# A change to a kernel

A Trainium2 kernel in Tile for eight cores. Each change is traced through the code before it is run; then its result is given, and at the end why.

## The inputs

From the reference program:

~~~python
D_MODEL = 1024
BATCH = 1
SEQ = 1024
DEPTH = 1
HEAD_DIM = 128
ATTN_GROUPS = ((128, 1), (512, 4), (2048, 16))
N_GROUPS = 3
HEADS_PER_GROUP = 4
ATTN_QKV_W = N_GROUPS * HEADS_PER_GROUP * HEAD_DIM
ATTN_OUT = HEADS_PER_GROUP * HEAD_DIM
CONV_CH = 512
CONV_WIDTH = 31
N_MEM = 256
N_XHEADS = 4
XATTN_W = N_XHEADS * HEAD_DIM
N_BRANCH = 3
D_FF = 2816
FFN_CONV_WIDTH = 3
N_BUCKETS = 32
MAX_DISTANCE = 2048
N_REL_HEADS = N_GROUPS * HEADS_PER_GROUP
RMS_EPS = 1e-6
LN_EPS = 1e-5
N_IN = 3 * ATTN_QKV_W + 2 * CONV_CH + XATTN_W + N_BRANCH * D_MODEL
IN_SPLITS = (ATTN_QKV_W, 2 * ATTN_QKV_W, 3 * ATTN_QKV_W,
             3 * ATTN_QKV_W + CONV_CH, 3 * ATTN_QKV_W + 2 * CONV_CH,
             3 * ATTN_QKV_W + 2 * CONV_CH + XATTN_W)
kernel_name = "hybrid_gated_dilated_conformer_block"
_drawn_inputs = setup_float32
def setup_float32(seed: int = 0) -> dict:
    key = jax.random.key(0)
    ks = iter(jax.random.split(key, 32))
    nrm = lambda shape, scale: scale * jax.random.normal(next(ks), shape, jnp.float32)
    L = DEPTH
    return {
        "x": nrm((BATCH, SEQ, D_MODEL), 1.0),
        "mem": nrm((BATCH, N_MEM, D_MODEL), 1.0),
        "rel_bias_table": nrm((N_BUCKETS, N_REL_HEADS), 0.2),
        "attn_norm_w": 1.0 + nrm((L, D_MODEL), 0.02),
        "w_in": nrm((L, D_MODEL, N_IN), D_MODEL ** -0.5),
        "b_gate": nrm((L, N_BRANCH * D_MODEL), 0.02),
        "q_norm_w": 1.0 + nrm((L, N_GROUPS, HEAD_DIM), 0.02),
        "k_norm_w": 1.0 + nrm((L, N_GROUPS, HEAD_DIM), 0.02),
        "w_attn_o": nrm((L, ATTN_OUT, D_MODEL), ATTN_OUT ** -0.5),
        "conv_dw_w": nrm((L, CONV_WIDTH, CONV_CH), CONV_WIDTH ** -0.5),
        "conv_dw_b": nrm((L, CONV_CH), 0.02),
        "conv_ln_w": 1.0 + nrm((L, CONV_CH), 0.02),
        "conv_ln_b": nrm((L, CONV_CH), 0.02),
        "w_conv_o": nrm((L, CONV_CH, D_MODEL), CONV_CH ** -0.5),
        "mem_norm_w": 1.0 + nrm((L, D_MODEL), 0.02),
        "w_mem_kv": nrm((L, D_MODEL, 2 * XATTN_W), D_MODEL ** -0.5),
        "xq_norm_w": 1.0 + nrm((L, HEAD_DIM), 0.02),
        "xk_norm_w": 1.0 + nrm((L, HEAD_DIM), 0.02),
        "w_cross_o": nrm((L, XATTN_W, D_MODEL), XATTN_W ** -0.5),
        "w_out": nrm((L, D_MODEL, D_MODEL), D_MODEL ** -0.5),
        "ffn_norm_w": 1.0 + nrm((L, D_MODEL), 0.02),
        "w_up": nrm((L, D_MODEL, 2 * D_FF), D_MODEL ** -0.5),
        "ffn_conv_w": nrm((L, FFN_CONV_WIDTH, 2 * D_FF), FFN_CONV_WIDTH ** -0.5),
        "ffn_conv_b": nrm((L, 2 * D_FF), 0.02),
        "w_down": nrm((L, D_FF, D_MODEL), D_FF ** -0.5),
    }
def setup_float32(seed=0):
    import zlib
    import numpy as np
    out = dict(_drawn_inputs(seed))
    spreads = {}
    factors = {'rel_bias_table': 4.21,
     'attn_norm_w': 6.904,
     'b_gate': 8.0,
     'q_norm_w': 8.0,
     'k_norm_w': 8.0,
     'conv_dw_b': 22.068,
     'conv_ln_w': 33.485,
     'conv_ln_b': 35.491,
     'mem_norm_w': 8.0,
     'xq_norm_w': 8.0,
     'xk_norm_w': 8.0,
     'ffn_norm_w': 15.25,
     'ffn_conv_b': 15.006}
    for name, (base, spread) in spreads.items():
        noise = np.random.default_rng([zlib.crc32(name.encode()), seed]).standard_normal(out[name].shape)
        drawn = base * np.exp(spread * noise) if base else spread * noise
        out[name] = __import__('jax').numpy.asarray(drawn.astype(out[name].dtype))
    for name, factor in factors.items():
        out[name] = (out[name] * factor).astype(out[name].dtype)
    return out
def setup_inputs():
    return {k: jnp.asarray(v).astype(jnp.bfloat16) for k, v in setup_float32(0).items()}
~~~

## The kernel

This version passes the check below.

~~~python
import math
import ml_dtypes
import numpy as np
import concourse.bass as bass
import concourse.tile as tile
from concourse import mybir
BF = mybir.dt.bfloat16
F32 = mybir.dt.float32
ACT = mybir.ActivationFunctionType
ALU = mybir.AluOpType
AX = mybir.AxisListType
NEG = -1e30
L0, L1, L2 = 383, 511, 639
LT = 2 * L0 + L1 + L2
def input_shard_spec():
    return {}
def _bucket(dist):
    d = np.maximum(dist.astype(np.float32), np.float32(1.0))
    large = 16 + (np.log(d / np.float32(16)) / np.float32(math.log(2048 / 16)) * np.float32(16)).astype(np.int32)
    large = np.minimum(large, 31)
    return np.where(dist < 16, dist, large)
def _tables():
    oh = np.zeros((2, 33, LT), np.float32)
    for p in range(2):
        col = 0
        lines = (
            (L0, 255, lambda d: 2 * d, 1),
            (L0, 255, lambda d: 2 * d + 2 * p - 1, 1),
            (L1, 383, lambda d: d // 2 if d % 2 == 0 else -1, 4),
            (L2, 511, lambda d: d // 8 if d % 8 == 0 else -1, 16),
        )
        for n, off, step, dil in lines:
            for i in range(n):
                s = step(off - i)
                if 0 <= s <= 128:
                    oh[p, int(_bucket(np.array(s * dil))), col + i] = 1
                else:
                    oh[p, 32, col + i] = 1
            col += n
    sel = np.zeros((2, 31, 2, 16, 2), np.float32)
    for p in range(2):
        for dl in range(16):
            taps = {(0, 0): 2 * dl, (0, 1): 2 * dl + 1 - 2 * p, (1, 0): 2 * dl + 2 * p - 1, (1, 1): 2 * dl}
            for (fi, fo), s in taps.items():
                if 0 <= s <= 30:
                    sel[p, 30 - s, fi, dl, fo] = 0.5
    d1 = np.zeros((128, 64), np.float32)
    d1[np.arange(128), np.arange(128) % 64] = 1
    hm = np.ones((8, 128), np.float32)
    hm[0] = 0
    b = ml_dtypes.bfloat16
    return oh.astype(b), sel.reshape(2, 31, 64).astype(b), d1.astype(b), np.eye(128).astype(b), hm
def kernel(tc, ins, outs):
    nc = tc.nc
    oh_np, sel_np, d1_np, id_np, hm_np = _tables()
    oh_d = nc.inline_tensor(oh_np, name="t_oh")
    sel_d = nc.inline_tensor(sel_np, name="t_sel")
    d1_d = nc.inline_tensor(d1_np, name="t_d1")
    id_d = nc.inline_tensor(id_np, name="t_id")
    hm_d = nc.inline_tensor(hm_np, name="t_hm")
    extd = nc.dram_tensor("ext_skew", [128, LT], BF)
    out = outs[0]
    sy, ac, gp, ve, pe = nc.sync, nc.scalar, nc.gpsimd, nc.vector, nc.tensor
    pid = nc.sync.partition_id()
    par = sy.snap(pid % 2)
    npar = sy.snap(1 - par)
    h128 = sy.snap((pid // 2) * 128)
    ch0 = sy.snap(pid * 64)
    t0 = sy.snap(pid * 128)
    thalo = sy.snap((pid * 128 + 1022) % 1024)
    hidx = sy.snap(pid // 2)
    x = ins["x"][0]
    w_in = ins["w_in"][0].rearrange("(k p) c -> p k c", p=128)
    w_mem = ins["w_mem_kv"][0].rearrange("(k p) c -> p k c", p=128)
    w_up = ins["w_up"][0].rearrange("(k p) (two c) -> p k two c", p=128, two=2)
    w_dn = ins["w_down"][0].rearrange("(k p) c -> p k c", p=128)
    xr = x.rearrange("(i two) d -> two i d", two=2)
    from contextlib import ExitStack
    es = ExitStack()
    with es:
        cst = es.enter_context(tc.sbuf_pool(name="cst", bufs=1))
        ring = es.enter_context(tc.sbuf_pool(name="ring", bufs=10))
        tmp = es.enter_context(tc.sbuf_pool(name="tmp", bufs=2))
        ps = es.enter_context(tc.psum_pool(name="ps", bufs=5))
        psc = es.enter_context(tc.psum_pool(name="psc", bufs=1))
        s1_stack = ExitStack()
        s1 = s1_stack.enter_context(tc.sbuf_pool(name="s1", bufs=1))
        def mm_ps(name):
            return ps.tile([128, 512], F32, name=name, tag="mm")
        def tr_ps(name):
            return ps.tile([128, 1024], BF, name=name, tag="mm")
        def wslot(shape, name):
            return ring.tile(shape, BF, name=name, tag="w")
        es.enter_context(tc.manual_schedule(engines={mybir.EngineType.Activation, mybir.EngineType.SP, mybir.EngineType.PE}))
        r128 = lambda a: a.rearrange("(c p) -> c p", p=128)
        ident = cst.tile([128, 128], BF, name="ident")
        ac.preload_act_table_set("natural_log_exp_and_others")
        ac.dma_start(out=ident[:], in_=id_d[:, :])
        vw1 = cst.tile([8, 128], BF, name="vw1")
        ac.dma_start(out=vw1[:], in_=r128(ins["attn_norm_w"][0]))
        vw = cst.tile([16, 128], BF, name="vw")
        gp.dma_start(out=vw[0:3, :], in_=ins["q_norm_w"][0])
        gp.dma_start(out=vw[3:6, :], in_=ins["k_norm_w"][0])
        gp.dma_start(out=vw[6:7, :], in_=ins["xq_norm_w"][:, :])
        gp.dma_start(out=vw[7:8, :], in_=ins["xk_norm_w"][:, :])
        gp.dma_start(out=vw[8:16, :], in_=r128(ins["mem_norm_w"][0]))
        va = cst.tile([65, 128], BF, name="va")
        ve.memset(va[:], 0.0)
        def vrow(eng, r, n, src):
            eng.dma_start(out=va[r:r + n, :], in_=src)
        xo = wslot([128, 4, 1024], "xo")
        xq = wslot([128, 4, 1024], "xq")
        for k in range(4):
            sy.dma_start(out=xo[:, k, :], in_=xr[bass.ds(par, 1), k * 128:(k + 1) * 128, :].rearrange("o p d -> (o p) d"))
        wq = wslot([128, 3, 8, 128], "wq")
        wk = wslot([128, 3, 8, 128], "wk")
        wv = wslot([128, 8, 3, 128], "wv")
        for g in range(3):
            sy.dma_start(out=wq[:, g], in_=w_in[:, :, bass.ds(h128 + g * 512, 128)])
        for k in range(4):
            sy.dma_start(out=xq[:, k, :], in_=xr[bass.ds(npar, 1), k * 128:(k + 1) * 128, :].rearrange("o p d -> (o p) d"))
        for g in range(3):
            sy.dma_start(out=wk[:, g], in_=w_in[:, :, bass.ds(h128 + 1536 + g * 512, 128)])
        wzx = wslot([128, 8, 5, 64], "wzx")
        wz, wx = wzx[:, :, 0:3, :], wzx[:, :, 3:5, :]
        mx = wslot([128, 4, 1024], "mx")
        memx, xm = mx[:, 0:2, :], mx[:, 2, :]
        wm = wslot([128, 2, 8, 128], "wm")
        for t in range(2):
            sy.dma_start(out=mx[:, t, :], in_=ins["mem"][0, t * 128:(t + 1) * 128, :])
        sy.dma_start(out=wm[:, 0], in_=w_mem[:, :, bass.ds(h128, 128)])
        sy.dma_start(out=wzx[:, :, 3:5, :].rearrange("p k a c -> p k (a c)"), in_=w_in[:, :, bass.ds(h128 + 5632, 128)])
        for g in range(3):
            sy.dma_start(out=wv[:, :, g, :], in_=w_in[:, :, bass.ds(h128 + 3072 + g * 512, 128)])
        sy.dma_start(out=wm[:, 1], in_=w_mem[:, :, bass.ds(h128 + 512, 128)])
        sy.dma_start(out=wzx[:, :, 0, :], in_=w_in[:, :, bass.ds(ch0 + 4608, 64)])
        sy.dma_start(out=wzx[:, :, 1, :], in_=w_in[:, :, bass.ds(ch0 + 5120, 64)])
        gp.tensor_copy(wzx[:, :, 2, :], wzx[:, :, 0, :])
        tabc = s1.tile([32, 3], BF, name="tabc")
        with nc.allow_non_contiguous_dma(reason="three bias columns"):
            sy.dma_start(out=tabc[:, :], in_=ins["rel_bias_table"][:, :].rearrange("b (g f) -> f b g", g=3)[bass.ds(hidx, 1)].rearrange("o b g -> (o b) g"))
        oh = s1.tile([33, LT], BF, name="oh")
        sy.dma_start(out=oh[:], in_=oh_d[bass.ds(par, 1), :, :].rearrange("o p l -> (o p) l"))
        sel = s1.tile([31, 64], BF, name="sel")
        sy.dma_start(out=sel[:], in_=sel_d[bass.ds(par, 1), :, :].rearrange("o p l -> (o p) l"))
        cw = s1.tile([31, 64], BF, name="cw")
        sy.dma_start(out=cw[:], in_=ins["conv_dw_w"][0][:, bass.ds(ch0, 64)])
        for e in range(2):
            sy.dma_start(out=va[64:65, e * 64:(e + 1) * 64], in_=ins["conv_dw_b"][:, bass.ds(ch0, 64)])
        hm = cst.tile([128, 1], F32, name="hm")
        with nc.allow_non_contiguous_dma(reason="one mask column"):
            sy.dma_start(out=hm[:], in_=hm_d[bass.ds(pid, 1), :].rearrange("o p -> p o"))
        xh = cst.tile([2, 1024], BF, name="xh")
        for e in range(2):
            sy.dma_start(out=mx[e * 64:(e + 1) * 64, 2, :], in_=x[bass.ds(t0, 128), :].rearrange("(i two) d -> two i d", two=2)[e])
        sy.dma_start(out=xh[:], in_=x[bass.ds(thalo, 2), :])
        d1 = s1.tile([128, 64], BF, name="d1")
        vrow(gp, 24, 24, r128(ins["b_gate"][0]))
        gp.dma_start(out=d1[:], in_=d1_d[:, :])
        vrow(gp, 0, 8, r128(ins["ffn_norm_w"][0]))
        vrow(gp, 48, 4, r128(ins["conv_ln_w"][0]))
        vrow(gp, 52, 4, r128(ins["conv_ln_b"][0]))
        vb = cst.tile([88, 2, 128], BF, name="vb")
        fw = ins["ffn_conv_w"][0].rearrange("k (c p) -> k c p", p=128)
        wg, wo, wout = [], [], []
        for c in range(6):
            t = wslot([128, 8, 512], f"wg{c}")
            o = 6144 + 1024 * (c % 3) + 512 * (c // 3)
            sy.dma_start(out=t[:], in_=w_in[:, :, o:o + 512])
            wg.append(t)
        for nm in ("w_attn_o", "w_cross_o", "w_conv_o"):
            t = wslot([128, 4, 1024], nm)
            sy.dma_start(out=t[:], in_=ins[nm][0].rearrange("(k p) c -> p k c", p=128))
            wo.append(t)
        for c in range(2):
            t = wslot([128, 8, 512], f"wout{c}")
            sy.dma_start(out=t[:], in_=ins["w_out"][0].rearrange("(k p) c -> p k c", p=128)[:, :, c * 512:(c + 1) * 512])
            wout.append(t)
        gp.dma_start(out=vb[0:44, 0, :], in_=fw[0])
        gp.dma_start(out=vb[44:88, 0, :], in_=fw[1])
        gp.dma_start(out=vb[0:44, 1, :], in_=fw[2])
        gp.dma_start(out=vb[44:88, 1, :], in_=r128(ins["ffn_conv_b"][0]))
        ones = {}
        for nm, v in (("o128", 1 / 128), ("o512", 1 / 512), ("o1024", 1 / 1024)):
            t = cst.tile([128, 128], BF, name=nm)
            ve.memset(t[:], v)
            ones[nm] = t
        vec = cst.tile([128, 65], F32, name="vec")
        vbT = cst.tile([128, 176], F32, name="vbT")
        wnT = cst.tile([128, 8], F32, name="wnT")
        vwT = cst.tile([128, 16], F32, name="vwT")
        pt = tr_ps("vw1_ps")
        pe.transpose(pt[:, 0:8], vw1[:], ident[0:8, 0:8])
        ve.tensor_copy(wnT[:], pt[:, 0:8])
        def small_vecs():
            pt = tr_ps("vw_ps")
            pe.transpose(pt[:, 0:16], vw[:], ident[0:16, 0:16])
            ve.tensor_copy(vwT[:], pt[:, 0:16])
            ve.tensor_scalar_mul(vwT[:, 0:3], vwT[:, 0:3], 128.0 ** -0.5)
            ve.tensor_scalar_mul(vwT[:, 6:7], vwT[:, 6:7], 128.0 ** -0.5)
        xT = s1.tile([128, 8, 1024], BF, name="xT")
        memT = s1.tile([128, 8, 256], BF, name="memT")
        eps6 = cst.tile([128, 1], F32, name="eps6")
        ve.memset(eps6[:], 1e-6)
        eps5 = cst.tile([128, 1], F32, name="eps5")
        ve.memset(eps5[:], 1e-5)
        def x_stats(src, ntile, nm):
            ss = s1.tile([128, ntile], F32, name="ss" + nm)
            dg = s1.tile([128, ntile, 128], BF, name="dg" + nm)
            for k in range(ntile):
                if k % 2 == 0:
                    junk = tmp.tile([128, 1024], BF, name=f"junk{nm}{k}", tag="junk", bufs=1)
                    ac.activation(junk[:], src[:, k, :], ACT.Square, scale=1.0 / 32, accum_out=ss[:, k:k + 1])
                else:
                    bn = tmp.tile([128, 2, 6], F32, name=f"bn{nm}{k}", tag="bn")
                    mv = tmp.tile([128, 2], F32, name=f"mv{nm}{k}", tag="bmv")
                    for c in range(2):
                        ve.bn_stats(bn[:, c, :], src[:, k, c * 512:(c + 1) * 512])
                    ve.bn_aggr(mv[:], bn[:].rearrange("p a b -> p (a b)"))
                    ve.scalar_tensor_tensor(ss[:, k:k + 1], mv[:, 0:1], mv[:, 0:1], mv[:, 1:2], ALU.mult, ALU.add)
                if k % 2:
                    c = ss[:, k - 1:k + 1]
                    ac.activation(c, c, ACT.Ln, bias=eps6[:])
                    ac.activation(c, c, ACT.Exp, scale=-0.5)
                    for t in (k - 1, k):
                        ve.tensor_scalar_mul(dg[:, t, :], ident[:], ss[:, t:t + 1])
            return dg
        def x_trans(src, dg, t0, nt, dstT, wT, wcol, col0, nm):
            per = 4 // nt
            for kb in range(0, 8, per):
                pt = mm_ps(f"xt_{nm}{kb}")
                for kk in range(per):
                    for t in range(nt):
                        pe.matmul(pt[:, (kk * nt + t) * 128:(kk * nt + t + 1) * 128], rhs=dg[:, t0 + t, :],
                                  lhsT=src[:, t0 + t, (kb + kk) * 128:(kb + kk + 1) * 128], start=True, stop=True)
                for kk in range(per):
                    o = dstT[:, kb + kk, col0:col0 + nt * 128]
                    i = pt[:, kk * nt * 128:(kk + 1) * nt * 128]
                    w = wT[:, wcol + kb + kk:wcol + kb + kk + 1]
                    if (kb + kk) % 2:
                        ac.activation(o, i, ACT.Copy, scale=w)
                    else:
                        ve.tensor_scalar_mul(o, i, w)
        dgo = x_stats(xo, 4, "o")
        x_trans(xo, dgo, 0, 2, xT, wnT, 0, 0, "o0")
        x_trans(xo, dgo, 2, 2, xT, wnT, 0, 256, "o1")
        def proj(lhs_of_k, col0, n, name, rhs=None):
            p_ = mm_ps(name)
            r = xT if rhs is None else rhs
            for k in range(8):
                pe.matmul(p_[:, 0:n], lhsT=lhs_of_k(k), rhs=r[:, k, col0:col0 + n], start=(k == 0), stop=(k == 7))
            return p_
        pq = []
        def flush(n=0):
            while len(pq) > n:
                pq.pop(0)()
        def qknorm(p_, n, wc, dst, name):
            sq = tmp.tile([128, 512], BF, name="sq" + name, tag="sq")
            ac.activation(sq[:, 0:n], p_[:, 0:n], ACT.Square)
            def rest():
                ms = mm_ps("ms" + name)
                pe.matmul(ms[:, 0:n], lhsT=ones["o128"][:], rhs=sq[:, 0:n], start=True, stop=True)
                rs = tmp.tile([128, 512], F32, name="rstd" + name, tag="rstd")
                ac.activation(rs[:, 0:n], ms[:, 0:n], ACT.Ln, bias=eps6[:])
                ac.activation(rs[:, 0:n], rs[:, 0:n], ACT.Exp, scale=-0.5)
                ve.scalar_tensor_tensor(dst, p_[:, 0:n], vwT[:, wc:wc + 1], rs[:, 0:n], ALU.mult, ALU.mult)
            pq.append(rest)
            flush(1)
        QT = [s1.tile([128, 512], BF, name=f"QT{g}") for g in range(3)]
        KT = [None, s1.tile([128, 512], BF, name="KT1"), s1.tile([128, 512], BF, name="KT2")]
        K0T = s1.tile([128, 2, 512], BF, name="K0T")
        def kproj(g, f, dst):
            p_ = proj(lambda k: wk[:, g, k, :], 512 * f, 512, f"k{g}{f}")
            qknorm(p_, 512, 3 + g, dst, f"k{g}{f}")
        for g in range(3):
            p_ = proj(lambda k: wq[:, g, k, :], 0, 512, f"q{g}")
            qknorm(p_, 512, g, QT[g][:], f"q{g}")
            if g == 0:
                small_vecs()
                dgq = x_stats(xq, 4, "q")
        kproj(0, 0, K0T[:, 0, :])
        x_trans(xq, dgq, 0, 4, xT, wnT, 0, 512, "q")
        kproj(1, 0, KT[1][:])
        kproj(2, 0, KT[2][:])
        dgm = x_stats(memx, 2, "m")
        kproj(0, 1, K0T[:, 1, :])
        p_ = proj(lambda k: wx[:, k].rearrange("p a c -> p (a c)"), 0, 512, "xq")
        XQT = s1.tile([128, 512], BF, name="XQT")
        qknorm(p_, 512, 6, XQT[:], "xq")
        tab33 = s1.tile([33, 3, 128], BF, name="tab33")
        ve.memset(tab33[32:33, :, :], NEG)
        ve.tensor_copy(tab33[0:32, :, :], tabc[:, :].unsqueeze(2).to_broadcast([32, 3, 128]))
        ext = s1.tile([128, LT], BF, name="ext")
        col = 0
        for n, g in ((L0, 0), (L0, 0), (L1, 1), (512, 2), (L2 - 512, 2)):
            pb = mm_ps(f"ext{col}")
            pe.matmul(pb[:, 0:n], lhsT=tab33[:, g, :], rhs=oh[:, col:col + n], start=True, stop=True)
            ve.tensor_copy(ext[:, col:col + n], pb[:, 0:n])
            col += n
        gp.dma_start(out=extd[:, :], in_=ext[:])
        bias = s1.tile([128, 1408], BF, name="bias")
        def skew(off, dims):
            return bass.AP(extd, off, [[LT - 1, 128]] + dims)
        for f in range(2):
            gp.dma_start(out=bias[:, 256 * f:256 * f + 256], in_=skew(f * L0 + 255 - 128, [[1, 256]]))
        gp.dma_start(out=bias[:, 512:896], in_=skew(2 * L0 + 383 - 256, [[1, 384]]))
        gp.dma_start(out=bias[:, 896:1408], in_=skew(2 * L0 + L1 + 511 - 384, [[1, 512]]))
        x_trans(memx, dgm, 0, 2, memT, vwT, 8, 0, "m")
        p_ = proj(lambda k: wm[:, 0, k, :], 0, 256, "mk", rhs=memT)
        mKT = s1.tile([128, 256], BF, name="mKT")
        qknorm(p_, 256, 7, mKT[:], "mk")
        VO = s1.tile([128, 4, 3, 128], BF, name="VO")
        VX = s1.tile([128, 4, 128], BF, name="VX")
        mV = s1.tile([128, 2, 128], BF, name="mV")
        def v_own(t):
            p_ = mm_ps(f"vo{t}")
            for k in range(8):
                pe.matmul(p_[:, 0:384], lhsT=xT[:, k, t * 128:(t + 1) * 128],
                          rhs=wv[:, k, :, :].rearrange("p a b -> p (a b)"), start=(k == 0), stop=(k == 7))
            ve.tensor_copy(VO[:, t].rearrange("p a b -> p (a b)"), p_[:, 0:384])
        def v_oth():
            p_ = mm_ps("vx")
            for t in range(4):
                for k in range(8):
                    pe.matmul(p_[:, t * 128:(t + 1) * 128], lhsT=xT[:, k, 512 + t * 128:512 + (t + 1) * 128],
                              rhs=wv[:, k, 0, :], start=(k == 0), stop=(k == 7))
            ve.tensor_copy(VX[:].rearrange("p a b -> p (a b)"), p_[:])
        def v_mem():
            p_ = mm_ps("mv")
            for t in range(2):
                for k in range(8):
                    pe.matmul(p_[:, t * 128:(t + 1) * 128], lhsT=memT[:, k, t * 128:(t + 1) * 128], rhs=wm[:, 1, k, :],
                              start=(k == 0), stop=(k == 7))
            ve.tensor_copy(mV[:].rearrange("p a b -> p (a b)"), p_[:, 0:256])
        pt = tr_ps("va_ps")
        pe.transpose(pt[:, 0:65], va[:], ident[0:65, 0:65])
        ve.tensor_copy(vec[:], pt[:, 0:65])
        ve.tensor_scalar_mul(vec[:, 24:48], vec[:, 24:48], 0.5)
        pw = mm_ps("wtab")
        for f in range(2):
            pe.matmul(pw[64 * f:64 * f + 64, 0:32], lhsT=cw[:], rhs=sel[:, 32 * f:32 * f + 32], start=True, stop=True)
        wt = s1.tile([128, 32], BF, name="wt")
        ve.tensor_copy(wt[:], pw[:, 0:32])
        A = s1.tile([128, 32, 64], BF, name="A")
        gp.tensor_tensor(A[:], d1[:].unsqueeze(1).to_broadcast([128, 32, 64]),
                         wt[:].unsqueeze(2).to_broadcast([128, 32, 64]), ALU.mult)
        upad = s1.tile([128, 528], BF, name="upad")
        ve.memset(upad[:, 0:16], 0.0)
        th = s1.tile([128, 512], BF, name="th")
        def zc(f):
            p_ = proj(lambda k: wz[:, k, f:f + 2, :].rearrange("p a c -> p (a c)"), 512 * f, 512, f"zc{f}")
            go, vo = (64, 0) if f == 0 else (0, 64)
            ac.activation(th[vo:vo + 64, :], p_[go:go + 64, :], ACT.Tanh, scale=0.5)
            ve.scalar_tensor_tensor(upad[vo:vo + 64, 16:528], th[vo:vo + 64, :], 1.0, p_[vo:vo + 64, :], ALU.add, ALU.mult)
        v_own(0)
        flush()
        ac.preload_act_table_set("exp_and_others")
        src = cst.tile([128, 8, 3, 65], BF, name="a2a_src")
        recv = cst.tile([128, 8, 3, 65], BF, name="a2a_dst")
        gp.memset(src[:, 0, :, 0], 0.0)
        f130 = lambda a: a.rearrange("p e i -> p (e i)")
        xTm = cst.tile([128, 8, 2, 65], BF, name="xTm")
        xrT = cst.tile([128, 8, 2, 65], BF, name="xrT")
        vpid = ve.partition_id()
        voff = ve.snap((vpid // 2) * 128 + (vpid % 2) * 64)
        vhal = ve.snap((vpid * 64 + 511) % 512)
        for e in range(2):
            base = ve.snap((vpid + e) % 2 * 512)
            ve.tensor_copy(xTm[:, :, e, 1:65], xT[:, :, bass.ds(ve.snap(base + voff), 64)])
            ve.tensor_copy(xTm[:, :, e, 0:1], xT[:, :, bass.ds(ve.snap(base + vhal), 1)])
        pt = tr_ps("mt")
        ph = tr_ps("mh")
        for k in range(8):
            pe.transpose(pt[:, k * 128:(k + 1) * 128], xm[:, k * 128:(k + 1) * 128], ident[:])
        for k in range(8):
            pe.transpose(ph[:, 2 * k:2 * k + 2], xh[:, k * 128:(k + 1) * 128], ident[0:2, 0:2])
        ve.tensor_copy(xrT[:, :, :, 1:65], pt[:].rearrange("p (k e i) -> p k e i", k=8, e=2))
        ve.tensor_copy(xrT[:, :, :, 0], ph[:, 0:16].rearrange("p (k e) -> p k e", k=8))
        G = cst.tile([128, 8, 3, 130], BF, name="G")
        def gate(m):
            p_ = mm_ps(f"g{m}")
            for b in range(3):
                w = wg[(m // 4) * 3 + b]
                for k in range(8):
                    pe.matmul(p_[:, b * 130:(b + 1) * 130], lhsT=w[:, k, (m % 4) * 128:(m % 4 + 1) * 128],
                              rhs=f130(xTm[:, k]), start=(k == 0), stop=(k == 7))
            for b in range(3):
                ac.activation(G[:, m, b, :], p_[:, b * 130:(b + 1) * 130], ACT.Tanh,
                              bias=vec[:, 24 + b * 8 + m:25 + b * 8 + m], scale=0.5)
        def softmax(sc, n, name):
            nm = tmp.tile([128, 1], F32, name="nm" + name, tag="nm", bufs=4)
            ve.tensor_reduce(nm[:], sc, AX.X, ALU.max, negate=True)
            P = tmp.tile([128, 1408 if n > 256 else 256], BF, name="P" + name, tag="P" + name[0], bufs=2)
            l = tmp.tile([128, 1], F32, name="l" + name, tag="l", bufs=4)
            ac.activation(P[:, 0:n], sc, ACT.Exp, bias=nm[:], accum_out=l[:])
            ve.reciprocal(l[:], l[:])
            ve.tensor_scalar_mul(P[:, 0:n], P[:, 0:n], l[:])
            return P
        def p_trans(P, n, vt, dst, name):
            PT = tmp.tile([128, 1408 if n > 256 else 256], BF, name="PT" + name, tag="PT" + name[0], bufs=2)
            nt = n // 128
            for c in range(0, nt, 8):
                m = min(8, nt - c)
                pt = tr_ps(f"pt{name}{c}")
                for i in range(m):
                    pe.transpose(pt[:, i * 128:(i + 1) * 128], P[:, (c + i) * 128:(c + i + 1) * 128], ident[:])
                hs = (m // 2) * 128
                if hs:
                    ac.activation(PT[:, c * 128:c * 128 + hs], pt[:, 0:hs], ACT.Copy)
                ve.tensor_copy(PT[:, c * 128 + hs:(c + m) * 128], pt[:, hs:m * 128])
            return PT, nt, vt, dst, name
        def pv(PT, nt, vt, dst, name):
            po = mm_ps("po" + name)
            for i in range(nt):
                pe.matmul(po[:, 0:128], lhsT=vt(i), rhs=PT[:, i * 128:(i + 1) * 128], start=(i == 0), stop=(i == nt - 1))
            ve.tensor_copy(dst, po[:, 0:128].rearrange("p (a b) -> p a b", a=2))
        def scores(k):
            sc = psc.tile([128, 1536], F32, name=f"sc{k}", tag="sc")
            segs = []
            n0, n1, n2 = min(k, 1) + 1, min(k, 2) + 1, k + 1
            for f in range(2):
                for d in range(n0):
                    segs.append((-f, 256 * f + (2 - n0 + d) * 128, k - n0 + 1 + d))
            for d in range(n1):
                segs.append((1, 512 + (3 - n1 + d) * 128, k - n1 + 1 + d))
            for d in range(n2):
                segs.append((2, 896 + (4 - n2 + d) * 128, d))
            runs = []
            for i, (g, bc, kt) in enumerate(segs):
                if runs and runs[-1][0] == g and i % 4 != 0:
                    runs[-1][4] += 1
                else:
                    runs.append([g, bc, kt, i, 1])
            opened = set()
            for g, bc, kt, i, m in runs:
                o = sc[:, i * 128:(i + m) * 128]
                if g <= 0:
                    kr = K0T[:, -g, kt * 128:(kt + m) * 128]
                else:
                    kr = KT[g][:, kt * 128:(kt + m) * 128]
                pe.matmul(o, lhsT=QT[max(g, 0)][:, k * 128:(k + 1) * 128], rhs=kr, start=True, stop=False)
                pe.matmul(o, lhsT=ident[:], rhs=bias[:, bc:bc + m * 128], start=False, stop=True)
            nseg = len(segs)
            def vt(i, segs=segs):
                g, _, kt = segs[i]
                return VX[:, kt, :] if g < 0 else VO[:, kt, g, :]
            n = nseg * 128
            return (softmax(sc[:, 0:n], n, f"a{k}"), n, vt, src[:, 2 * k:2 * k + 2, 0, 1:65], f"a{k}")
        def xscores(k):
            sc = mm_ps(f"xs{k}")
            pe.matmul(sc[:, 0:256], lhsT=XQT[:, k * 128:(k + 1) * 128], rhs=mKT[:], start=True, stop=True)
            return (softmax(sc[:, 0:256], 256, f"x{k}"), 256, lambda i: mV[:, i, :], src[:, 2 * k:2 * k + 2, 1, 1:65], f"x{k}")
        def conv_mm():
            p_ = mm_ps("conv")
            for dl in range(16):
                pe.matmul(p_[:], lhsT=A[:, 2 * dl:2 * dl + 2, :].rearrange("p a c -> p (a c)"),
                          rhs=upad[:, 16 - dl:528 - dl], start=(dl == 0), stop=(dl == 15))
            ve.tensor_scalar_add(src[:, :, 2, 1:65], p_[:].rearrange("p (a b) -> p a b", a=8), vec[:, 64:65])
        items = [(fn, k) for k in range(4) for fn in (scores, xscores)]
        st, tt = {}, {}
        st[0] = items[0][0](0)
        st[1] = items[1][0](0)
        v_oth()
        v_mem()
        v_own(1)
        fill = {1: lambda: (zc(0), zc(1)), 3: lambda: (v_own(2), conv_mm()), 5: lambda: (v_own(3), gate(0))}
        for i in range(9):
            if i < 8:
                tt[i] = p_trans(*st[i])
            if i + 2 < 8:
                fn, k = items[i + 2]
                st[i + 2] = fn(k)
            if i in fill:
                fill[i]()
            if i:
                pv(*tt[i - 1])
        ve.tensor_copy(src[:, 1:8, :, 0], src[:, 0:7, :, 64])
        groups = [list(range(8))]
        with tc.collective(replica_groups=groups, shared_outs=[recv[:]], sems=1) as cc:
            (rsem,) = cc.sems
            inc = cc.remote_dma_broadcast_einops(
                recv[:].rearrange("p r s c -> p r (s c)"), src[:].rearrange("p r s c -> p r (s c)"),
                remote_sem=rsem, rearrange="R p S c -> S p R c")
            cc.wait_inc(rsem, inc, acquire=[recv[:]])
        s1_stack.close()
        ring2 = es.enter_context(tc.sbuf_pool(name="ring2", bufs=7))
        wu, wd = [], []
        nslot = [0]
        def wslot2(shape, name):
            nslot[0] += 1
            if nslot[0] <= 2 or nslot[0] > 9:
                return wslot(shape, name)
            return ring2.tile(shape, BF, name=name, tag="w2")
        for c in range(11):
            t = wslot2([128, 8, 2, 256], f"wu{c}")
            for e in range(2):
                sy.dma_start(out=t[:, :, e, :], in_=w_up[:, :, e, c * 256:(c + 1) * 256])
            wu.append(t)
            if c % 2 == 1 or c == 10:
                n = 4 if c < 10 else 2
                t = wslot2([128, 4, 1024], f"wd{c // 2}")
                sy.dma_start(out=t[:, 0:n, :], in_=w_dn[:, 4 * (c // 2):4 * (c // 2) + n, :])
                wd.append(t)
        pt = tr_ps("vb_ps")
        for c in range(2):
            pe.transpose(pt[:, c * 88:(c + 1) * 88], vb[:, c, :], ident[0:88, 0:88])
        ve.tensor_copy(vbT[:], pt[:, 0:176])
        for m in range(1, 8):
            gate(m)
        U = cst.tile([128, 4, 2, 65], BF, name="U")
        rv = recv[:].rearrange("p (a two) s c -> p a two s c", two=2)
        ve.tensor_copy(U[0:64, :, 0, :], rv[0:64, :, 0, 2, :])
        ve.tensor_copy(U[0:64, :, 1, :], rv[64:128, :, 0, 2, :])
        ve.tensor_copy(U[64:128, :, 1, :], rv[0:64, :, 1, 2, :])
        ve.tensor_copy(U[64:128, :, 0, :], rv[64:128, :, 1, 2, :])
        pst = mm_ps("ln")
        for a in range(4):
            pe.matmul(pst[:, 0:130], lhsT=ones["o512"][:], rhs=f130(U[:, a]), start=(a == 0), stop=(a == 3))
        Uc = cst.tile([128, 4, 130], BF, name="Uc")
        ve.tensor_tensor(Uc[:], U[:].rearrange("p a e i -> p a (e i)"),
                         pst[:, 0:130].unsqueeze(1).to_broadcast([128, 4, 130]), ALU.subtract)
        ac.preload_act_table_set("natural_log_exp_and_others")
        Us = cst.tile([128, 4, 130], BF, name="Us")
        ve.tensor_mul(Us[:], Uc[:], Uc[:])
        def ln_var():
            pst2 = mm_ps("ln2")
            for a in range(4):
                pe.matmul(pst2[:, 0:130], lhsT=ones["o512"][:], rhs=Us[:, a], start=(a == 0), stop=(a == 3))
            rln = cst.tile([128, 130], F32, name="rln")
            ac.activation(rln[:], pst2[:, 0:130], ACT.Ln, bias=eps5[:])
            ac.activation(rln[:], rln[:], ACT.Exp, scale=-0.5)
            ac.preload_act_table_set("silu_and_others")
            ve.tensor_tensor(Uc[:], Uc[:], rln[:].unsqueeze(1).to_broadcast([128, 4, 130]), ALU.mult)
            for a in range(4):
                ac.activation(Us[:, a], Uc[:, a], ACT.Silu, bias=vec[:, 52 + a:53 + a], scale=vec[:, 48 + a:49 + a])
            ac.preload_act_table_set("natural_log_exp_and_others")
        mg = cst.tile([128, 8, 130], BF, name="mg")
        yps = {}
        def y_ac(m):
            yps[m] = p_ = mm_ps(f"y{m}")
            cs = slice(m * 128, (m + 1) * 128)
            for b, sec in ((0, 0), (2, 1)):
                for a in range(4):
                    pe.matmul(p_[:, b * 130:(b + 1) * 130].rearrange("p (e i) -> p e i", e=2), lhsT=wo[sec][:, a, cs],
                              rhs=recv[:, 2 * a:2 * a + 2, sec, :], start=(a == 0), stop=(a == 3))
        def y_u(m):
            p_ = yps[m]
            cs = slice(m * 128, (m + 1) * 128)
            for a in range(4):
                pe.matmul(p_[:, 130:260], lhsT=wo[2][:, a, cs], rhs=Us[:, a], start=(a == 0), stop=(a == 3))
            t = tmp.tile([128, 3, 130], BF, name=f"mgt{m}", tag="mgt")
            ve.scalar_tensor_tensor(t[:].rearrange("p a b -> p (a b)"), G[:, m].rearrange("p a b -> p (a b)"), 1.0,
                                    p_[:, 0:390], ALU.add, ALU.mult)
            ve.tensor_add(t[:, 0], t[:, 0], t[:, 1])
            ve.tensor_add(mg[:, m], t[:, 0], t[:, 2])
        for m in range(2):
            y_ac(m)
        ln_var()
        for m in range(2, 4):
            y_ac(m)
        for m in range(8):
            if m >= 4:
                y_ac(m)
            y_u(m)
        hT = cst.tile([128, 8, 130], BF, name="hT")
        hsq = cst.tile([128, 8, 130], BF, name="hsq")
        pss = mm_ps("hss")
        for m in range(8):
            p_ = mm_ps(f"h{m}")
            for k in range(8):
                pe.matmul(p_[:, 0:130], lhsT=wout[m // 4][:, k, (m % 4) * 128:(m % 4 + 1) * 128], rhs=mg[:, k],
                          start=(k == 0), stop=(k == 7))
            ve.scalar_tensor_tensor(hT[:, m], p_[:, 0:130], 0.5, f130(xrT[:, m]), ALU.mult, ALU.add)
            ac.activation(hsq[:, m], hT[:, m], ACT.Square)
            if m == 0:
                hw = cst.tile([128, 8, 130], BF, name="hw")
            gp.tensor_scalar_mul(hw[:, m], hT[:, m], vec[:, m:m + 1])
            pq.append(lambda m=m: pe.matmul(pss[:, 0:130], lhsT=ones["o1024"][:], rhs=hsq[:, m], start=(m == 0), stop=(m == 7)))
            flush(1)
        flush()
        rh = cst.tile([128, 130], F32, name="rh")
        ac.activation(rh[:], pss[:, 0:130], ACT.Ln, bias=eps6[:])
        ac.activation(rh[:], rh[:], ACT.Exp, scale=-0.5)
        ac.preload_act_table_set("silu_and_others")
        rh3 = rh[:].rearrange("p (e i) -> p e i", e=2)
        ve.tensor_scalar_mul(rh3[:, :, 0], rh3[:, :, 0], hm[:])
        hn = cst.tile([128, 8, 2, 65], BF, name="hn")
        for m in range(8):
            ve.scalar_tensor_tensor(f130(hn[:, m]), hT[:, m], vec[:, m:m + 1], rh[:], ALU.mult, ALU.mult)
        gT = cst.tile([128, 22, 128], BF, name="gT")
        acc = psc.tile([128, 1024], F32, name="acc", tag="sc")
        hv = hT[:].rearrange("p m (e i) -> p m e i", e=2)
        hmain = cst.tile([128, 8, 2, 64], BF, name="hmain")
        ve.tensor_copy(hmain[:], hv[:, :, :, 1:65])
        def up_tile(i):
            p_ = mm_ps(f"up{i}")
            w = wu[i // 2]
            cs = slice((i % 2) * 128, (i % 2) * 128 + 128)
            for e in range(2):
                for k in range(8):
                    pe.matmul(p_[:, e * 130:(e + 1) * 130], lhsT=w[:, k, e, cs], rhs=(hw[:, k] if i < 2 else f130(hn[:, k])),
                              start=(k == 0), stop=(k == 7))
            ub = tmp.tile([128, 2, 2, 65], BF, name=f"ub{i}", tag="ub", bufs=3)
            if i < 2:
                ve.tensor_tensor(ub[:].rearrange("p a e i -> p a (e i)"), p_[:, 0:260].rearrange("p (a c) -> p a c", a=2),
                                 rh[:].unsqueeze(1).to_broadcast([128, 2, 130]), ALU.mult)
            else:
                ac.activation(ub[:].rearrange("p a e i -> p (a e i)"), p_[:, 0:260], ACT.Copy)
            cv = []
            for e in range(2):
                c = e * 22 + i
                u = ub[:, e]
                t = tmp.tile([128, 2, 64], BF, name=f"cv{i}{e}", tag=f"cv{e}", bufs=3)
                up2 = u if i < 2 else p_[:, e * 130:(e + 1) * 130].rearrange("p (e i) -> p e i", e=2)
                ac.activation(t[:], up2[:, :, 1:65], ACT.Identity,
                              bias=vbT[:, 132 + c:133 + c], scale=vbT[:, 88 + c:89 + c])
                odd = u[:, 1, 0:64]
                swap = bass.AP(odd.tensor, odd.offset, [list(odd.ap[0]), [-64, 2], [1, 64]])
                ve.scalar_tensor_tensor(t[:], swap, vbT[:, 44 + c:45 + c], t[:], ALU.mult, ALU.add)
                ve.scalar_tensor_tensor(t[:], u[:, :, 0:64], vbT[:, c:c + 1], t[:], ALU.mult, ALU.add)
                cv.append(t)
            return cv
        def glu(i, cv):
            ac.activation(cv[1][:], cv[1][:], ACT.Silu)
            ve.tensor_mul(gT[:, i, :].rearrange("p (e i) -> p e i", e=2), cv[0][:], cv[1][:])
        def down(i):
            for n in range(2):
                pe.matmul(acc[:, n * 512:(n + 1) * 512], lhsT=gT[:, i, :], rhs=wd[i // 4][:, i % 4, n * 512:(n + 1) * 512],
                          start=(i == 0), stop=(i == 21), skip_group_check=True)
        prev = None
        for i in range(22):
            cv = up_tile(i)
            if prev is not None:
                glu(i - 1, prev)
            prev = cv
            if i >= 3:
                down(i - 3)
        glu(21, prev)
        for i in (19, 20):
            down(i)
        for m in range(8):
            pe.matmul(acc[:, m * 128:(m + 1) * 128], lhsT=hmain[:, m].rearrange("p e i -> p (e i)"), rhs=ident[:],
                      start=False, stop=False, skip_group_check=True)
        down(21)
        res = cst.tile([128, 1024], BF, name="res")
        ve.tensor_copy(res[:, 0:512], acc[:, 0:512])
        ac.activation(res[:, 512:1024], acc[:, 512:1024], ACT.Copy)
        ov = out[0].rearrange("(r i two) d -> two i r d", r=8, two=2)
        for c in range(2):
            every = wslot([128, 8, 512], f"every{c}")
            with tc.collective(replica_groups=groups, shared_outs=[every[:]], sems=1) as cc:
                (rsem,) = cc.sems
                inc = cc.remote_dma_broadcast_einops(every[:], res[:, c * 512:(c + 1) * 512], remote_sem=rsem,
                                                     repeat="R p f -> S p R f")
                cc.wait_inc(rsem, inc, acquire=[every[:]])
            for e in range(2):
                (sy if e == 0 else ac).dma_start(out=ov[e][:, :, c * 512:(c + 1) * 512], in_=every[64 * e:64 * e + 64, :, :])
~~~

## The check

Each version is built for the chip and then run in the instruction-level simulator with its race detector on. The run must end, and the outputs must be finite and agree with the reference within bounds. A version can fail by a data race, a semaphore race, a deadlock, NaN or inf, wrong values, a read of memory that it has not written, or a refusal by the build. The simulator fills memory that was never written with NaN and refuses most reads of bytes that still belong to an earlier tile. Tile gives a tile its slot at its first write; tiles of one tag take their slots in the order in which the code first writes them, while other ready work may be reordered; a deadlock over slots is found when the kernel is built.

## Change 1, to the kernel above

~~~diff
--- before.py
+++ after.py
@@ -4,6 +4,7 @@
 import concourse.bass as bass
 import concourse.tile as tile
 from concourse import mybir
+from concourse.libnrt import PhysicalAddress, get_dma_mask_from_physical, logical_to_physical_core_id
 BF = mybir.dt.bfloat16
 F32 = mybir.dt.float32
 ACT = mybir.ActivationFunctionType
@@ -112,6 +113,11 @@
         xq = wslot([128, 4, 1024], "xq")
         for k in range(4):
             sy.dma_start(out=xo[:, k, :], in_=xr[bass.ds(par, 1), k * 128:(k + 1) * 128, :].rearrange("o p d -> (o p) d"))
+        tabc = s1.tile([32, 3], BF, name="tabc")
+        with nc.allow_non_contiguous_dma(reason="three bias columns"):
+            sy.dma_start(out=tabc[:, :], in_=ins["rel_bias_table"][:, :].rearrange("b (g f) -> f b g", g=3)[bass.ds(hidx, 1)].rearrange("o b g -> (o b) g"))
+        oh = s1.tile([33, LT], BF, name="oh")
+        sy.dma_start(out=oh[:], in_=oh_d[bass.ds(par, 1), :, :].rearrange("o p l -> (o p) l"))
         wq = wslot([128, 3, 8, 128], "wq")
         wk = wslot([128, 3, 8, 128], "wk")
         wv = wslot([128, 8, 3, 128], "wv")
@@ -136,11 +142,6 @@
         sy.dma_start(out=wzx[:, :, 0, :], in_=w_in[:, :, bass.ds(ch0 + 4608, 64)])
         sy.dma_start(out=wzx[:, :, 1, :], in_=w_in[:, :, bass.ds(ch0 + 5120, 64)])
         gp.tensor_copy(wzx[:, :, 2, :], wzx[:, :, 0, :])
-        tabc = s1.tile([32, 3], BF, name="tabc")
-        with nc.allow_non_contiguous_dma(reason="three bias columns"):
-            sy.dma_start(out=tabc[:, :], in_=ins["rel_bias_table"][:, :].rearrange("b (g f) -> f b g", g=3)[bass.ds(hidx, 1)].rearrange("o b g -> (o b) g"))
-        oh = s1.tile([33, LT], BF, name="oh")
-        sy.dma_start(out=oh[:], in_=oh_d[bass.ds(par, 1), :, :].rearrange("o p l -> (o p) l"))
         sel = s1.tile([31, 64], BF, name="sel")
         sy.dma_start(out=sel[:], in_=sel_d[bass.ds(par, 1), :, :].rearrange("o p l -> (o p) l"))
         cw = s1.tile([31, 64], BF, name="cw")
@@ -272,21 +273,6 @@
         def kproj(g, f, dst):
             p_ = proj(lambda k: wk[:, g, k, :], 512 * f, 512, f"k{g}{f}")
             qknorm(p_, 512, 3 + g, dst, f"k{g}{f}")
-        for g in range(3):
-            p_ = proj(lambda k: wq[:, g, k, :], 0, 512, f"q{g}")
-            qknorm(p_, 512, g, QT[g][:], f"q{g}")
-            if g == 0:
-                small_vecs()
-                dgq = x_stats(xq, 4, "q")
-        kproj(0, 0, K0T[:, 0, :])
-        x_trans(xq, dgq, 0, 4, xT, wnT, 0, 512, "q")
-        kproj(1, 0, KT[1][:])
-        kproj(2, 0, KT[2][:])
-        dgm = x_stats(memx, 2, "m")
-        kproj(0, 1, K0T[:, 1, :])
-        p_ = proj(lambda k: wx[:, k].rearrange("p a c -> p (a c)"), 0, 512, "xq")
-        XQT = s1.tile([128, 512], BF, name="XQT")
-        qknorm(p_, 512, 6, XQT[:], "xq")
         tab33 = s1.tile([33, 3, 128], BF, name="tab33")
         ve.memset(tab33[32:33, :, :], NEG)
         ve.tensor_copy(tab33[0:32, :, :], tabc[:, :].unsqueeze(2).to_broadcast([32, 3, 128]))
@@ -305,6 +291,21 @@
             gp.dma_start(out=bias[:, 256 * f:256 * f + 256], in_=skew(f * L0 + 255 - 128, [[1, 256]]))
         gp.dma_start(out=bias[:, 512:896], in_=skew(2 * L0 + 383 - 256, [[1, 384]]))
         gp.dma_start(out=bias[:, 896:1408], in_=skew(2 * L0 + L1 + 511 - 384, [[1, 512]]))
+        for g in range(3):
+            p_ = proj(lambda k: wq[:, g, k, :], 0, 512, f"q{g}")
+            qknorm(p_, 512, g, QT[g][:], f"q{g}")
+            if g == 0:
+                small_vecs()
+                dgq = x_stats(xq, 4, "q")
+        kproj(0, 0, K0T[:, 0, :])
+        x_trans(xq, dgq, 0, 4, xT, wnT, 0, 512, "q")
+        kproj(1, 0, KT[1][:])
+        kproj(2, 0, KT[2][:])
+        dgm = x_stats(memx, 2, "m")
+        kproj(0, 1, K0T[:, 1, :])
+        p_ = proj(lambda k: wx[:, k].rearrange("p a c -> p (a c)"), 0, 512, "xq")
+        XQT = s1.tile([128, 512], BF, name="XQT")
+        qknorm(p_, 512, 6, XQT[:], "xq")
         x_trans(memx, dgm, 0, 2, memT, vwT, 8, 0, "m")
         p_ = proj(lambda k: wm[:, 0, k, :], 0, 256, "mk", rhs=memT)
         mKT = s1.tile([128, 256], BF, name="mKT")
@@ -588,7 +589,7 @@
         for m in range(8):
             ve.scalar_tensor_tensor(f130(hn[:, m]), hT[:, m], vec[:, m:m + 1], rh[:], ALU.mult, ALU.mult)
         gT = cst.tile([128, 22, 128], BF, name="gT")
-        acc = psc.tile([128, 1024], F32, name="acc", tag="sc")
+        acc = psc.tile([128, 1536], F32, name="acc", tag="sc")
         hv = hT[:].rearrange("p m (e i) -> p m e i", e=2)
         hmain = cst.tile([128, 8, 2, 64], BF, name="hmain")
         ve.tensor_copy(hmain[:], hv[:, :, :, 1:65])
@@ -623,10 +624,17 @@
         def glu(i, cv):
             ac.activation(cv[1][:], cv[1][:], ACT.Silu)
             ve.tensor_mul(gT[:, i, :].rearrange("p (e i) -> p e i", e=2), cv[0][:], cv[1][:])
-        def down(i):
-            for n in range(2):
-                pe.matmul(acc[:, n * 512:(n + 1) * 512], lhsT=gT[:, i, :], rhs=wd[i // 4][:, i % 4, n * 512:(n + 1) * 512],
-                          start=(i == 0), stop=(i == 21), skip_group_check=True)
+        pieces = ((0, 512, 0), (512, 256, 512), (768, 256, 1024))
+        def down(i, n):
+            c0, w, b0 = pieces[n]
+            pe.matmul(acc[:, b0:b0 + w], lhsT=gT[:, i, :], rhs=wd[i // 4][:, i % 4, c0:c0 + w],
+                      start=(i == 0), stop=False, skip_group_check=True)
+        def resid(n):
+            c0, w, b0 = pieces[n]
+            for m in range(c0 // 128, (c0 + w) // 128):
+                o = b0 + m * 128 - c0
+                pe.matmul(acc[:, o:o + 128], lhsT=hmain[:, m].rearrange("p e i -> p (e i)"), rhs=ident[:],
+                          start=False, stop=True, skip_group_check=True)
         prev = None
         for i in range(22):
             cv = up_tile(i)
@@ -634,24 +642,40 @@
                 glu(i - 1, prev)
             prev = cv
             if i >= 3:
-                down(i - 3)
+                down(i - 3, 0)
         glu(21, prev)
-        for i in (19, 20):
-            down(i)
-        for m in range(8):
-            pe.matmul(acc[:, m * 128:(m + 1) * 128], lhsT=hmain[:, m].rearrange("p e i -> p (e i)"), rhs=ident[:],
-                      start=False, stop=False, skip_group_check=True)
-        down(21)
-        res = cst.tile([128, 1024], BF, name="res")
-        ve.tensor_copy(res[:, 0:512], acc[:, 0:512])
-        ac.activation(res[:, 512:1024], acc[:, 512:1024], ACT.Copy)
+        for i in range(5):
+            down(i, 1)
+        for i in (19, 20, 21):
+            down(i, 0)
+        resid(0)
+        for i in range(5, 22):
+            down(i, 1)
+        resid(1)
+        for i in range(22):
+            down(i, 2)
+        resid(2)
         ov = out[0].rearrange("(r i two) d -> two i r d", r=8, two=2)
-        for c in range(2):
-            every = wslot([128, 8, 512], f"every{c}")
-            with tc.collective(replica_groups=groups, shared_outs=[every[:]], sems=1) as cc:
-                (rsem,) = cc.sems
-                inc = cc.remote_dma_broadcast_einops(every[:], res[:, c * 512:(c + 1) * 512], remote_sem=rsem,
-                                                     repeat="R p f -> S p R f")
-                cc.wait_inc(rsem, inc, acquire=[every[:]])
-            for e in range(2):
-                (sy if e == 0 else ac).dma_start(out=ov[e][:, :, c * 512:(c + 1) * 512], in_=every[64 * e:64 * e + 64, :, :])
+        evs = [wslot([128, 8, w], f"every{c}") for c, (_, w, _) in enumerate(pieces)]
+        with tc.collective(replica_groups=groups, shared_outs=[e[:] for e in evs], sems=3) as cc:
+            for c, (c0, w, b0) in enumerate(pieces):
+                res = cst.tile([128, w], BF, name=f"res{c}")
+                ve.tensor_copy(res[:, 0:w // 2], acc[:, b0:b0 + w // 2])
+                ac.activation(res[:, w // 2:w], acc[:, b0 + w // 2:b0 + w], ACT.Copy)
+                ve.tensor_copy(evs[c][:, 0, :], res[:])
+                for arm in tc.SwitchCoreId([mybir.EngineType.Pool], n=512):
+                    rank = arm.logical % 8
+                    base = arm.logical - rank
+                    def phys(r):
+                        return logical_to_physical_core_id(base + r, arm.node_id_4)
+                    if rank:
+                        pa = PhysicalAddress.from_phys(phys(0), node_id=arm.node_id_4)
+                        cc.remote_dma(evs[c][:, rank, :], res[:], remote_sem=cc.sems[c], pid=pa.pnc, routing_id=pa.rid,
+                                      dma_engine_mask=get_dma_mask_from_physical(phys(rank), phys(0)))
+                    else:
+                        if c == 0:
+                            cc.wait_entry_barrier(synchronizes=[e[:] for e in evs])
+                        n = sum(bin(get_dma_mask_from_physical(phys(r), phys(0))).count("1") for r in range(1, 8))
+                        cc.wait_inc(cc.sems[c], n, acquire=[evs[c][:]])
+                for e in range(2):
+                    (sy if e == 0 else ac).dma_start(out=ov[e][:, :, c0:c0 + w], in_=evs[c][64 * e:64 * e + 64, :, :])
~~~

### Trace

1. Hunks in order.
 - A `libnrt` import is added.
 - The `tabc` and `oh` loads move ahead of `wq` on the SP queue. The tiles stay in `s1`.
 - The tab33/ext/extd/bias block moves before the Q/K projections. It uses PSUM tag `mm`, DRAM `extd`, and the VectorE, PE and GpSimd queues.
 - `acc` grows from 1024 to 1536 fp32 under tag `sc`.
 - `down(i, n)` and `resid(n)` work in `pieces` (0,512,0), (512,256,512), (768,256,1024).
 - The tail order changes: piece 0 streams, pieces 1 and 2 run afterwards.
 - Two broadcasts become one collective with three semaphores, three `evs` tiles in tag `w`, and three `res` tiles. Sends go only to rank 0, and the output stores sit inside the loop.

2. Moved loads. Who writes `tabc` and `oh` before their first reads? The two `sy.dma_start` lines, now after the four `xo` loads. `hidx` and `par` are snapped at the top. `tab33` is written by `memset` on row 32 and by the copy on rows 0 to 31, so all 33 rows exist before the `ext` matmul. Columns run 383+383+511+512+127 = 1916 = LT. Closed.

3. Moved block and PSUM slots. Tag `mm` has 5 slots. The five `pb` tiles come after the `x_trans` tiles of `xo`, and each is released by `ve.tensor_copy(ext[:, col:col + n], pb[:, 0:n])`. Could PE stall on a later instruction of its own? The `ext` matmuls need only `tab33` and `oh`, neither of which depends on a projection. The pending list `pq` is empty there; formerly one `rest` was held across this block. At the new seam, `qknorm` of `xq` leaves one `rest` holding its PSUM tile, and `x_trans(memx, ...)` follows with four tiles (per = 2). Each of those frees when its copies finish, independently of `rest`. The `mk` projection then takes a slot, and `flush(1)` emits the held `rest`. No cycle appears.

4. `extd` order. The write `gp.dma_start(out=extd[:, :], ...)` and the `skew` reads keep their text order and their queue. The Trainium skill states that DMAs on one queue are not ordered by completion, so the order rests on the dependency tracked through the `extd` handle. Both sides still name it. The readers of `bias` in `scores` stay later.

5. `acc` banks. 1536 × 4 = 6144 B is 3 banks, equal to the `sc` tile. With 5 `mm` banks the sum is 8. Piece 0 fills bank 0, piece 1 occupies columns 512..767 in bank 1, and piece 2 occupies 1024..1279 in bank 2. Does one group's `start` clear another's bits? The Trainium skill says `first_mm` clears the 2 KiB bank on the written quadrants. Each piece has its own bank, and `start=(i == 0)` occurs once per piece. Closed.

6. Trips of `down`. Piece 0: the loop gives i = 0 (at i=3) to 18 (at i=21), then 19, 20, 21, making 22. Piece 1: 0..4, then 5..21, making 22. Piece 2: 0..21. For i=21, `wd[5][:, 1, c0:c0+w]` lies in the two loaded rows. `resid(0)` covers m=0..3 at 0..511, `resid(1)` covers m=4,5 at 512 and 640, and `resid(2)` covers m=6,7 at 1024 and 1152. Every column receives its residual with `stop=True`, accumulated on set bits. Values agree with the old sum.

7. Evacuation. VectorE and ScalarE now read halves of one bank, for example 0..255 and 256..511 of bank 0. The Trainium skill makes two engines reading one bank at once a collision. Tile serialises same-bank accesses of one tensor on two engines, so the two copies are ordered. Bank 2, which PE fills, is a different bank. `res` sizes are 1024+512+512 = 2048 B, the old total.

8. Ring slots. Before `evs`, tag `w` has 8+6+3+2 = 19 tiles, then wu0, wu1 and eight from wu6 to wd5, giving 29. The three `evs` need three of ten slots. wu0, wu1 and wu6 end with up tiles 3 and 13, before any `evs` write. The copies into `evs` come in order c=0,1,2. No slot cycle.

9. Queue cycle. ScalarE's order is the `res0` copy, the c=0 store, then the `res1` copy. On core 0 that store follows `cc.wait_inc(cc.sems[0], ...)` on Pool. Does it need anything a sender cannot yet give? A sender's first send needs at least its own `res0` and core 0's entry. Core 0 passes `wait_entry_barrier` before waiting for the arrivals. The sender's own c=0 store does not gate its c=0 send. Each `sems[c]` is separate, so c=1 arrivals cannot fill c=0. The count is the sum of mask bits over r=1..7, for each r the mask given to that sender. How `remote_dma` counts is unseen.

10. Local row. `ve.tensor_copy(evs[c][:, 0, :], res[:])` writes rank 0's row, and remote sends write rows 1..7, disjoint. `acquire=[evs[c][:]]` precedes the store on core 0. All eight rows are present there.

11. What do cores 1..7 store? They write only row 0 with their own `res`, and the store reads rows 0..7. Rows 1..7 hold what the slot held. Likely `ve.tensor_copy(evs[c][:, 0, :], ...)` is the first write, so it gives the whole slot to `evs` on every core. The older bytes are finite weights, hence no NaN. If ownership is judged byte by byte, or if every core's output is compared, this fails. The printed lines do not say which core's output is compared. Only rank 0 holds a full result.

12. Stores. `ov[e][:, :, c0:c0 + w]` is [64, 8, w], matching `evs[c][64 * e:64 * e + 64, :, :]`. The pieces tile 0..1023. Legal.

13. Weighing. Arithmetic, banks, slots and core 0's handshake close. The riskiest access is the store of rows 1..7 on cores 1..7. What bears on it is the first write handing over the slot, together with core 0's full acquire, and this closes it only if the full result is taken from core 0. The forecast is a narrow pass, with an unwritten read as the main alternative.

Verdict before the run: it passes the check (chance of passing: 55 in 100).

### Result

The version read memory that it had not written, or went out of bounds.

~~~text
concourse.bass_interp.WorkerFailure: Worker process crashed during simulation: 2 (exit code 1), 3 (exit code 1)
Worker 2 raised RuntimeError: Attempt to read data for sbuf tensor every0_2329 (id: 245) accessed memory that's potentially conflicting with
- wu0_1079 (line 94, id: 142)
(The other workers' errors are in this exception's `raised`, and on stderr.)
~~~

## Trying a fix

Step 11 found this fault. Workers 2 and 3 crashed; worker 2's `every0` read met bytes of `wu0`, since only row 0 was written there. The unconditional store set it off. It belongs in rank 0's arm, where `wait_inc` acquires the tile; all three pieces need this.

~~~diff
--- before.py
+++ after.py
@@ -678,4 +678,4 @@
                         n = sum(bin(get_dma_mask_from_physical(phys(r), phys(0))).count("1") for r in range(1, 8))
                         cc.wait_inc(cc.sems[c], n, acquire=[evs[c][:]])
-                for e in range(2):
-                    (sy if e == 0 else ac).dma_start(out=ov[e][:, :, c0:c0 + w], in_=evs[c][64 * e:64 * e + 64, :, :])
+                        for e in range(2):
+                            gp.dma_start(out=ov[e][:, :, c0:c0 + w], in_=evs[c][64 * e:64 * e + 64, :, :])
~~~

Cores 1 to 7 no longer read `evs`, and rank 0 reads after its arm's count. Pool owns the switch, so its queue carries the stores; rank 0 sends nothing that a waiting store could hold back. Seven peer rows and one local row fill each tile. The risks are a check that wants output from every core, DMAs inside the arms being refused, and the count `n`, which the first fault may have hidden. A pass is moderately likely. Chance of passing: 66 in 100.

The patched version passed the check.

The pass confirms that rank 0 gathers all three pieces, that DMAs inside the arms are accepted, and that stores from the other ranks are not needed. It does not test the three pieces apart, nor a chip, where the patched version was not run. The patch cures the fault: ranks 1 to 7 no longer read `evs`. It gives up the split of the stores over SP and ScalarE; Pool issues them all.

## Why change 1 failed

The deciding rule comes from the check's description: bytes that still belong to an earlier tile may as a rule not be read. The message shows that writing one row does not take over the rest. Before the change, `repeat="R p f -> S p R f"` delivered all eight rows to every core before the acquired read. On a chip, ranks 1 to 7 would likely store stale finite weights, and rank 0's result would stand if each rank stores to an output of its own, which the printed lines do not show (not run).

The trace in hindsight. Step 11 met the exact place, named byte-by-byte ownership as a case that fails, and still assumed the opposite: "is the first write, so it gives the whole slot to `evs` on every core". Slot allocation at first write was taken for ownership of every byte. The question of whose output is compared, on which step 13 partly rested the pass, has no bearing on this failure: a refused read stops the run whatever is compared. It does bear on the repair, since the patched version stores from rank 0 alone. "Finite weights, hence no NaN" answered the wrong one of the two memory checks.

Step 9 places the c=0 store after a wait "on Pool". `cc.wait_inc` by default executes nothing. It makes later accesses of `evs[c]` wait, and the join pads the other arms up to the largest count. The conclusion of no queue cycle survives.

To carry over. When a broadcast to all cores becomes a gather to one, check on each non-receiving core that every byte of the landing tile that this core reads is written there; a first write to one row allocates the slot but does not make the remaining bytes readable.
